# A change to a kernel

A Trainium2 kernel in Tile. Each change is traced through the code before it is run; then its result is given, and at the end why.

## The inputs

From the reference program:

~~~python
D_MODEL = 1024
BATCH = 1
SEQ = 256
DEPTH = 2
DEC_BATCH = 1
DEC_SEQ = 1024
PAST_LEN = 256
GRID_W = 64
N_HEADS = 8
N_KV = 2
HEAD_DIM = 64
GQA_G = N_HEADS // N_KV
ATT_W = N_HEADS * HEAD_DIM
KV_W = N_KV * HEAD_DIM
WINDOW = 128
BLOCK = 128
ROPE_BASE = 10000.0
LRU_W = 512
LRU_BLOCKS = 8
LRU_BD = LRU_W // LRU_BLOCKS
LRU_CONV = 4
LRU_C = 8.0
FNET_GROUPS = 4
FNET_W = 512
FNET_GD = FNET_W // FNET_GROUPS
HY_W = 512
HY_ORDER = 2
HY_CONV = 3
HY_BANDS = 16
HY_EMB = 1 + 2 * HY_BANDS
HY_HID = 64
HY_FILT = 2 * HY_ORDER * HY_W
HY_DECAY_MIN = math.log(100.0) / 1.5
HY_DECAY_MAX = math.log(100.0) / 0.3
EVEN_IN = ATT_W + 2 * KV_W + 2 * LRU_W
EVEN_OUT = ATT_W + LRU_W
ODD_IN = FNET_W + (HY_ORDER + 1) * HY_W
ODD_OUT = FNET_W + HY_W
D_FF = 4 * D_MODEL
N_MOD = 6
N_EVEN = (DEPTH + 1) // 2
N_ODD = DEPTH // 2
EPS = 1e-6
NEG = -1e30
kernel_name = 'hybrid_diffusion_prefix_step'
~~~

The reference program's inputs, by name, type and shape:

~~~text
x_prompt: float32 [1, 256, 1024]
x_sample: float32 [1, 1024, 1024]
c: float32 [1, 1024]
cache_k: float32 [1, 1, 256, 2, 64]
cache_v: float32 [1, 1, 256, 2, 64]
state_lru: float32 [1, 1, 2, 512]
c_ctx: float32 [1024]
mod_w: float32 [2, 1024, 6144]
mod_b: float32 [2, 6144]
norm_mix: float32 [2, 1024]
norm_mlp: float32 [2, 1024]
norm_final: float32 [1024]
mlp_w1: float32 [2, 1024, 4096]
mlp_w2: float32 [2, 4096, 1024]
ev_w_in: float32 [1, 1024, 1792]
ev_w_out: float32 [1, 1024, 1024]
attn_sink: float32 [1, 8]
lru_conv_w: float32 [1, 4, 512]
lru_conv_b: float32 [1, 512]
lru_w_r: float32 [1, 2, 8, 64, 64]
lru_b_r: float32 [1, 2, 512]
lru_w_i: float32 [1, 2, 8, 64, 64]
lru_b_i: float32 [1, 2, 512]
lru_lambda: float32 [1, 2, 512]
od_w_in: float32 [1, 1024, 2048]
od_w_out: float32 [1, 1024, 1024]
hy_conv_w: float32 [1, 3, 1536]
hy_conv_b: float32 [1, 1536]
hy_w1: float32 [1, 33, 64]
hy_b1: float32 [1, 64]
hy_w2: float32 [1, 64, 64]
hy_b2: float32 [1, 64]
hy_w3: float32 [1, 64, 2048]
hy_freq: float32 [1, 2, 64]
hy_log_decay: float32 [1, 2048]
hy_bias: float32 [1, 2, 512]
~~~

## The kernel

This version passes the check below. Parts that the changes do not touch are left out, as marked.

~~~python
import contextlib
import math
import numpy as np
import concourse.bass as bass
from concourse import mybir
F32 = mybir.dt.float32
F32R = mybir.dt.float32r
AF = mybir.ActivationFunctionType
ALU = mybir.AluOpType
AX = mybir.AxisListType
PSUM = bass.MemoryType.PSUM
DRAM = bass.MemoryType.DRAM
D = 1024
LP = 256
LS = 1024
NT = LP + LS
KD = D // 128
CH = [(0, 256, 0), (256, 512, 1), (768, 512, 1)]
HC = [(0, 258), (258, 512), (770, 512)]
HW = 1282
# ... lines 21 to 28 left out
FWD = {0: 0, 4: 1, 1: 2, 2: 5, 3: 8}
INV = {0: 11, 4: 13, 1: 15, 2: 18, 3: 21}
# ... lines 31 to 39 left out
def _dft_tables():
# ... lines 41 to 45 left out
    p0, p4 = ph(0)[:, :128], ph(4)[:, :128]
# ... lines 47 to 74 left out
def _const_arrays():
# ... lines 76 to 95 left out
    for d in range(2):
        for tt in range(10):
            L, t0 = (LS, tt * 128) if tt < 8 else (LP, (tt - 8) * 128)
# ... lines 99 to 106 left out
    cs, sn = np.zeros((64, LS)), np.zeros((64, LS))
# ... lines 108 to 126 left out
def _pack(i):
# ... lines 128 to 142 left out
    o["w1"] = np.stack([tiles(w) for w in A(i["mlp_w1"])])
# ... lines 144 to 146 left out
    cols = [wi[:, 512:640], wi[:, 640:768], wi[:, pr]]
    order = []
    for j in range(4):
        order += [wi[:, 768 + 128 * j:896 + 128 * j], wi[:, 1280 + 128 * j:1408 + 128 * j]]
    o["evi"] = tiles(np.concatenate(order + cols, axis=1))
# ... lines 152 to 192 left out
def f(ap):
    return ap.bitcast(F32)
def build(tc, a, out, dbg=None):
    nc = tc.nc
    V, S, G, T = nc.vector, nc.scalar, nc.gpsimd, nc.tensor
    ld = nc.sync.dma_start
    dbg = dbg or {}
    root = contextlib.ExitStack()
    cp = root.enter_context(tc.tile_pool(name="cp", bufs=1))
    tp = root.enter_context(tc.tile_pool(name="tp", bufs=4))
    wp = root.enter_context(tc.tile_pool(name="wp", bufs=2))
    gp = root.enter_context(tc.tile_pool(name="gp", bufs=SLOTS))
    dp = root.enter_context(tc.tile_pool(name="dp", bufs=1, space=DRAM))
# ... lines 206 to 211 left out
    def slot(name, shape, dt=F32, tag="g"):
        return gp.tile(shape, dt, tag=tag, name=name, bufs=SLOTS if tag == "g" else HSLOTS)
    def tmp(name, shape=(128, 512)):
        return tp.tile(list(shape), F32, tag="t", name=name)
    def bank():
        return psum["b"].tile([128, 512], F32, tag="b", name="pb")
    def tbank():
        return psum["t"].tile([128, 512], F32, tag="t", name="pt")
# ... lines 220 to 231 left out
    ident = const("ident", [128, 128])
# ... lines 233 to 243 left out
    qscr = dp.tile([4, 128, NT], F32, name="qscr")
# ... lines 245 to 251 left out
    def sub(eng, o, x, y):
        eng.tensor_tensor(o, x, y, ALU.subtract)
    def split(src, hi, lo, eng=None):
        S.copy(hi, src)
        sub(eng or V, lo, src, f(hi))
# ... lines 257 to 259 left out
        for (wh, wl), (mh, ml) in seq:
# ... lines 261 to 277 left out
    def modulation_pe(i, bk=tbank, tags=("wr",)):
        mss = []
        n = 0
        for jj in range(2):
            ps = None
            for h in range(2):
                for kk in range(2):
                    w = wp.tile([128, 4, 256], F32, tag=tags[n % len(tags)], name="mw")
                    n += 1
                    ld(w.rearrange("p k c -> p (k c)"), a["mw"][4 * i + 2 * jj + h, kk])
                    if ps is None:
                        ps = bk()
                    for g in range(4):
                        T.matmul(ps[32 * g:32 * g + 32, 256 * h:256 * h + 256], st[:, 4 * kk + g, :], w[:, g, :],
                                 start=(kk == 0), stop=(kk == 1))
                    if len(tags) == 1:
                        yield
            ms = tmp("ms")
            S.copy(ms, ps)
            mss.append(ms)
            if len(tags) > 1:
                yield
        p2 = bk()
        for c in range(8):
            T.matmul(p2[:, 2 * c:2 * c + 2], mss[c // 4][:, 128 * (c % 4):128 * (c % 4) + 128], sel, start=True, stop=True)
        V.tensor_tensor(mod[0][i], p2[:, 0:16].rearrange("p (c s) -> p c s", s=2),
                        mb[:, 0, 8 * i:8 * i + 8].unsqueeze(2).to_broadcast([128, 8, 2]), ALU.add)
    def modulation(l, which):
        for hf in range(2):
            cb = cp.tile([128, 2, 512], F32, tag="cb", name="cb")
            for s_ in range(2):
                ld(cb[:, s_], cscr[s_:s_ + 1, 512 * hf:512 * hf + 512].to_broadcast([128, 512]))
            for i in which:
                for c in range(8):
                    w, j = tmp("mt"), tmp("mj")
                    ld(w, a["mt"][l, i, hf, c // 2, :, 512 * (c % 2):512 * (c % 2) + 512])
                    for s_ in range(2):
                        V.scalar_tensor_tensor(j if s_ == 0 else w, w, 1.0, cb[:, s_], ALU.mult, ALU.mult,
                                               accum_out=macc[:, i, hf, c, s_:s_ + 1])
                    if c % 2:
                        yield
        for i in which:
            m = mod[l][i]
            V.tensor_tensor(m, macc[:, i, 0], macc[:, i, 1], ALU.add)
            V.tensor_tensor(m, m, mb[:, l, 8 * i:8 * i + 8].unsqueeze(2).to_broadcast([128, 8, 2]), ALU.add)
        yield
    def drain(g):
        for _ in g:
            pass
    def pull(g, n=1):
        for _ in range(n):
            next(g, None)
# ... lines 330 to 334 left out
    def load_tab(cls, inv, where):
        t0 = (INV if inv else FWD)[cls]
# ... lines 337 to 347 left out
    def sp2(src, name, eng=None, tag="g"):
        hi, lo = slot(name + "h", [128, 2, 512], F32R, tag), slot(name + "l", [128, 2, 512], F32R, tag)
# ... lines 350 to 370 left out
    def hidden(filler):
# ... lines 372 to 374 left out
        for lay in range(2):
            t1 = slot("sa", [128, NT])
# ... lines 377 to 396 left out
        for d in range(2):
            own, oth = slice(64 * d, 64 * d + 64), slice(64 - 64 * d, 128 - 64 * d)
# ... lines 399 to 441 left out
    def filt_sq(o, q):
        L = 0 if q else 1
        for i, src in enumerate((o.E[q], o.O[q])):
# ... lines 445 to 450 left out
    def filt_stats(o):
        n = o.n
        ps = tbank()
        for L in (1, 0):
            acc = o.acc[L]
            V.tensor_tensor(acc[:, 0], acc[:, 0], acc[:, 1], ALU.add)
            for c in range(4):
                T.matmul(ps[:, 4 * L + c:4 * L + c + 1], acc[:, 0, 128 * c:128 * c + 128], ones[:, 0:1], start=True, stop=True)
        w = tp.tile([128, 4, 8], F32, tag="fv", name="fv", bufs=1)
# ... lines 460 to 462 left out
        V.reciprocal(r, t)
# ... lines 464 to 468 left out
        V.tensor_tensor(bn.rearrange("p (l c) -> p l c", c=4), bn.rearrange("p (l c) -> p l c", c=4),
                        hbias[:, 4 * n:4 * n + 4].unsqueeze(1).to_broadcast([128, 2, 4]), ALU.mult)
        V.tensor_copy(rcol[:, n, 0], r[:, 0:4])
        V.tensor_scalar(rcol[:, n, 1], r[:, 4:8], 4.0, None, ALU.mult)
        pr = tbank()
        T.transpose(pr[0:8, 0:128], bn, ident)
# ... lines 475 to 477 left out
    def filt_out(dst, cls, tab, Ar, Ai, nr):
        for ri in range(2):
            kt = slot("kt", [128, nr, 512])
            for m in range(nr):
                ps = bank()
                fwd_mm(ps, cls, tab, Ar, Ai, ri, m)
                S.copy(kt[:, m, :], ps)
            ld(dst[ri], kt.rearrange("p a b -> p (a b)"))
    def filt_pre(o, odd):
        E = V if o.n else G
        if not odd:
            x = [o.E[q] for q in range(1, 5)]
            t0, t1 = s4("t0"), s4("t1")
            V.tensor_tensor(t0, x[0], x[2], ALU.add)
            V.tensor_tensor(t1, x[1], x[3], ALU.add)
            E.tensor_tensor(x[0], x[0], x[2], ALU.subtract)
            V.tensor_tensor(x[2], t0, t1, ALU.add)
            E.tensor_tensor(x[3], x[3], x[1], ALU.subtract)
            V.tensor_tensor(t0, t0, t1, ALU.subtract)
            o.inp = {0: (x[2], None), 4: (t0, None), 2: (x[0], x[3])}
        else:
            x = [o.O[q] for q in range(1, 5)]
            t0, t1 = s4("t0"), s4("t1")
            E.tensor_tensor(t0, x[3], x[1], ALU.subtract)
            V.tensor_tensor(t1, x[1], x[3], ALU.add)
            V.scalar_tensor_tensor(x[1], t0, -RC, x[0], ALU.mult, ALU.add)
            V.scalar_tensor_tensor(x[3], t1, -RC, x[2], ALU.mult, ALU.subtract)
            V.scalar_tensor_tensor(t0, t0, RC, x[0], ALU.mult, ALU.add)
            V.scalar_tensor_tensor(t1, t1, -RC, x[2], ALU.mult, ALU.add)
            o.inp = {1: (x[1], x[3]), 3: (t0, t1)}
    def filt_s(o, cls):
        r, i = o.inp[cls] if cls < 5 else ((o.O if cls == 9 else o.E)[0], None)
        o.s[cls] = (sp2(r, "ar", None, "h"), sp2(i, "ai", V if o.n else G, "h") if i is not None else None)
# ... lines 511 to 526 left out
    def norm_tile(s, k, x, defer=False):
        sq = slot("nsq", [128, NT], F32, "h" if defer else "g")
        S.activation(sq, x, AF.Square)
        if s.acc is None:
# ... lines 531 to 534 left out
        if s.coef is not None and not defer:
            norm_h(s, k)
    def norm_h(s, k):
        x = s.x[k]
        hi, lo = slot(f"hh{k}", [128, HW], F32R), slot(f"hl{k}", [128, HW], F32R)
        for si, (c0, d0, n) in enumerate(((0, 0, 256), (256, 258, 1024))):
            S.activation(hi[:, d0:d0 + n], x[:, c0:c0 + n], AF.Copy, scale=s.coef[:, k, si:si + 1])
            V.scalar_tensor_tensor(lo[:, d0:d0 + n], x[:, c0:c0 + n], s.coef[:, k, si:si + 1], f(hi[:, d0:d0 + n]), ALU.mult, ALU.subtract)
        split(s.shift[:, k, :], hi[:, 256:258], lo[:, 256:258])
        s.h.append((hi, lo))
    def norm_end(s):
        ps = tbank()
        for t in range(10):
            T.matmul(ps[:, t:t + 1], s.acc[:, 128 * t:128 * t + 128], ones[:, 0:1], start=True, stop=True)
        w = tp.tile([128, 3, 10], F32, tag="nv", name="nv", bufs=2)
        v, r, q = w[:, 0], w[:, 1], w[:, 2]
        V.tensor_scalar(v, ps[:, 0:10], 1.0 / D, EPS, ALU.mult, ALU.add)
        S.activation(r, v, AF.Sqrt)
        V.reciprocal(r, r)
        V.tensor_tensor(q, r, r, ALU.mult)
        V.tensor_tensor(q, q, v, ALU.mult)
        V.tensor_scalar(q, q, -0.5, 1.5, ALU.mult, ALU.add)
        V.tensor_tensor(r, r, q, ALU.mult)
        R = cp.tile([128, NT], F32, tag="R", name="R")
        for c0, N, _ in CH:
            nt, t0 = N // 128, c0 // 128
            dg = tmp("dg", (128, 4, 128))[:, 0:nt]
            V.tensor_tensor(dg, ident.unsqueeze(1).to_broadcast([128, nt, 128]),
                            r[:, t0:t0 + nt].unsqueeze(2).to_broadcast([128, nt, 128]), ALU.mult)
            p2 = tbank()
            T.matmul(p2[:, 0:N], ones, dg.rearrange("p a b -> p (a b)"), start=True, stop=True)
            S.copy(R[:, c0:c0 + N], p2[:, 0:N])
        return R
    def wload(src, n=1024):
        raw = wp.tile([128, 1024], F32, tag="wr", name="wr")[:, 0:n]
        ld(raw, src)
        hi = wp.tile([128, 1024], F32R, tag="wh", name="wh")[:, 0:n]
        lo = wp.tile([128, 1024], F32R, tag="wl", name="wl")[:, 0:n]
        split(raw, hi, lo)
        return hi, lo
    def proj(w, wofs, wstride, hs, cols, nk=8, order=None):
        ps = [bank() for _ in cols]
        order = order or range(nk)
        for ki, k in enumerate(order):
            sl = slice(wofs + wstride * k, wofs + wstride * k + 128)
            for pi, (wi, hi) in enumerate(((0, 0), (0, 1), (1, 0))):
                for c, (c0, N) in enumerate(cols):
                    T.matmul(ps[c][:, 0:N], w[wi][:, sl], hs[k][hi][:, c0:c0 + N],
                             start=(ki == 0 and pi == 0), stop=(ki == nk - 1 and pi == 2))
        return ps
    NC = [(c0, N) for c0, N, _ in CH]
    def bvec(ps):
        b = tp.tile([128, 2], F32, tag="bv", name="bv", bufs=4)
        S.copy(b, ps[0][:, 256:258])
        return b
    def evac(ps, R, dst, bias=True):
        b = bvec(ps)
        for c, (c0, N, s) in enumerate(CH):
            V.tensor_tensor(dst(c0, N), ps[c][:, 0:N], R[:, c0:c0 + N], ALU.mult)
        S.activation(dst(0, 256), dst(0, 256), AF.Identity, bias=b[:, 0:1])
        S.activation(dst(256, 1024), dst(256, 1024), AF.Identity, bias=b[:, 1:2])
    def update(ps, gate, m, xold, xnew):
        for c, (c0, N, s) in enumerate(CH):
            V.scalar_tensor_tensor(xnew[:, c0:c0 + N], ps[c][:, 0:N], gate[:, m, s:s + 1],
                                   xold[:, c0:c0 + N], ALU.mult, ALU.add)
    NH = NT // 2
    HN = [(0, 256), (256, 384)]
    def acc_part(s, m, x, c0, c1, sq, last):
        if m == 0:
            S.activation(s.acc[:, c0:c1], x[:, c0:c1], AF.Square)
        else:
            S.activation(sq, x[:, c0:c1], AF.Square)
            (V if last else G).tensor_tensor(s.acc[:, c0:c1], s.acc[:, c0:c1], sq, ALU.add)
    def rms_part(s, c0, c1, dg):
        nb = (c1 - c0) // 128
        ps = tbank()
        for t in range(nb):
            T.matmul(ps[:, t:t + 1], s.acc[:, c0 + 128 * t:c0 + 128 * t + 128], ones[:, 0:1], start=True, stop=True)
        w = tp.tile([128, 3, 10], F32, tag="nv", name="nv", bufs=2)
# ... lines 614 to 616 left out
        V.reciprocal(r, r)
# ... lines 618 to 622 left out
        V.tensor_tensor(dg.rearrange("p (a b) -> p a b", b=128), ident.unsqueeze(1).to_broadcast([128, nb, 128]),
                        r.unsqueeze(2).to_broadcast([128, nb, 128]), ALU.mult)
        for z in range(0, c1 - c0, 384):
            n = min(384, c1 - c0 - z)
            p2 = bank()
            T.matmul(p2[:, 0:n], ones, dg[:, z:z + n], start=True, stop=True)
            S.copy(s.R[:, c0 + z:c0 + z + n], p2[:, 0:n])
    LO, HI = slice(0, NH), slice(NH, NT)
    PIECES = ((0, 256, 0), (256, NH, 1))
    def mlp_begin(s, xt):
        s.B = {n: [None] * 4 for n in ("11", "21", "T2", "T1", "T3", "22", "T4")}
        s.y = []
        def b_op(n, i, src, sh, tag="g"):
            t = slot(f"B{n}{i}", [128, 2, NH], F32R, tag)
            ps = ((0, NH, sh),) if not isinstance(sh, tuple) else tuple((p0, p1, sh[si]) for p0, p1, si in PIECES)
            for p0, p1, b_ in ps:
                if b_ is None:
                    S.copy(t[:, 0, p0:p1], src[:, p0:p1])
                else:
                    S.activation(t[:, 0, p0:p1], src[:, p0:p1], AF.Identity, bias=b_)
            for p0, p1, b_ in ps:
                if b_ is None:
                    r = V.tensor_tensor(t[:, 1, p0:p1], src[:, p0:p1], f(t[:, 0, p0:p1]), ALU.subtract)
                else:
                    r = V.scalar_tensor_tensor(t[:, 1, p0:p1], src[:, p0:p1], b_, f(t[:, 0, p0:p1]), ALU.add, ALU.subtract)
# ... lines 648 to 660 left out
    def mlp(l, xt, s, filler, nxt, final=False):
        PRE = 2
        R, B, b_op, pair = s.R, s.B, s.b_op, s.pair
        lo, hi = LO, HI
        sh = tp.tile([128, 4, 4], F32, tag="sd", name="sd", bufs=1)
# ... lines 666 to 670 left out
        def after(ins, n):
            return tc.issue_after(ins[-n].ins) if len(ins) >= n else contextlib.nullcontext()
        nw = [0]
        def wtile(src):
            t = wp.tile([128, 2, 512], F32R, tag=("wh", "wl")[nw[0] % 2], name="wt")
            nw[0] += 1
            S.copy(t[:, 0], src)
            sub(V, t[:, 1], src, f(t[:, 0]))
            return t
        def wraw(i):
            r = wp.tile([128, 1024], F32, tag="wr", name="wr")
            ld(r, a["w1"][l, i])
            return r[:, 0:512], r[:, 512:1024]
        def wprep():
            for j in range(16):
# ... lines 686 to 692 left out
                sub(G, a21, a11, a21)
                sub(G, a11, s1, a11)
# ... lines 695 to 697 left out
                sub(G, a12, a12, a11)
                yield wtile(a12)
                yield wtile(a22)
        def product(n, w):
            ps = [bank() for _ in HN]
# ... lines 703 to 758 left out
        for j in range(16):
# ... lines 760 to 777 left out
            G.tensor_tensor(u1[:, hi], t, u1[:, hi], ALU.add)
# ... lines 779 to 786 left out
            pull(filler, 2)
        def urow(r, i, tag):
# ... lines 789 to 791 left out
            split(t, uh, ul, G if i % 2 else V)
# ... lines 793 to 795 left out
        def xin(n):
            while len(xt) < min(n, 8):
                x = slot(f"xm{l}{len(xt)}", [128, NT])
                ld(x, xmid[len(xt)])
                xt.append(x)
        for fc in range(8):
# ... lines 802 to 804 left out
            for cpair in range(4):
                w = wload(a["w2"][l, fc, cpair])
                for c2 in range(2):
                    m = 2 * cpair + c2
                    xin(m + 2)
                    ps = proj(w, 128 * c2, 256, us, NC, nk=4)
# ... lines 811 to 813 left out
                if fc < 7:
                    nus.append(urow(4 * fc + 4 + cpair, cpair, "gh"[(fc + 1) % 2]))
                pull(filler)
            us = nus
        drain(filler)
        if final:
# ... lines 820 to 822 left out
            def finish(c0, c1):
                yield from rms_part(s, c0, c1, slot("dg", [128, c1 - c0]))
# ... lines 825 to 830 left out
            for c0, c1, cols in ((0, 768, ((0, 256, 0), (256, 512, 1))), (768, NT, ((768, 512, 1),))):
                for cpair in range(4):
                    w = wload(a["w2"][l, 7, cpair])
                    for c2 in range(2):
                        m = 2 * cpair + c2
                        ps = proj(w, 128 * c2, 256, us, [c[0:2] for c in cols], nk=4)
                        x = xt[m]
                        for c, (z0, N, si) in enumerate(cols):
                            V.scalar_tensor_tensor(x[:, z0:z0 + N], ps[c][:, 0:N], mod[l][5][:, m, si:si + 1],
                                                   x[:, z0:z0 + N], ALU.mult, ALU.add)
                        acc_part(s, m, x, c0, c1, slot("nsq", [128, c1 - c0]), m == 7)
                    if c0:
                        pull(fin)
                fin = finish(c0, c1)
            drain(fin)
        return xt
    def even_in(s, R, filler):
        hs = s.h
# ... lines 849 to 854 left out
        cb = ws[:, 16:20]
# ... lines 856 to 863 left out
        S.activation(e, e, AF.Exp, scale=-1.0)
        V.tensor_scalar(sg_, e, 2.0, None, ALU.add)
        V.reciprocal(sg_, sg_)
# ... lines 867 to 883 left out
        gw = [slot(f"gw{i}", [128, 2, 512]) for i in range(2)]
        for i in range(2):
            ld(gw[i], a["lrug"][2 * i:2 * i + 2].rearrange("j p c -> p j c"))
        FW = slice(2, 1285)
        def T5(n, tag="g"):
            return slot(n, [128, W2], F32, tag)
        def pc(c0):
            return 2 + c0 if c0 == 0 else 5 + c0
        def pads(t):
            for z0, zn in ((0, 2), (258, 3), (1285, 1)):
                G.memset(t[:, z0:z0 + zn], 0.0)
        def stage_a(j):
            w = wload(a["evi"][2 * j])
            ps = proj(w, 0, 128, hs, HC)
            xp = T5("xp")
            pads(xp)
            evac(ps, R, lambda c0, N: xp[:, pc(c0):pc(c0) + N])
            xc = T5("xc")
            S.activation(xc[:, FW], xp[:, FW], AF.Identity, scale=cw[:, j, 2:3], bias=cb[:, j:j + 1])
            for k, sh in ((0, -2), (1, -1), (3, 1)):
                V.scalar_tensor_tensor(xc[:, FW], xp[:, 2 + sh:1285 + sh], cw[:, j, k:k + 1], xc[:, FW], ALU.mult, ALU.add)
            ld(lscr[j, 0], xc[:, FW])
            step()
            w = wload(a["evi"][2 * j + 1])
            ps = proj(w, 0, 128, hs, HC)
            g = T5("g")
            pads(g)
            evac(ps, R, lambda c0, N: g[:, pc(c0):pc(c0) + N])
            ld(lscr[j, 1], g[:, FW])
            step()
        def stage_b(j, xc, g, banks):
            gt = {}
            for d in range(2):
                for t in range(2):
                    o = T5("gt", "h")
                    G.memset(o[:, 258:261], 0.0)
                    sl = slice((2 * d + t) * 128, (2 * d + t) * 128 + 128)
                    for c0, N, _ in CH:
                        p0 = pc(c0)
                        ps = banks()
                        T.matmul(ps[:, 0:N], gw[j // 2][:, j % 2, sl], xc[:, p0:p0 + N], start=True, stop=True)
                        S.activation(o[:, p0:p0 + N], ps[:, 0:N], AF.Tanh, scale=0.5, bias=(br, bi)[t][:, j, d:d + 1])
                        yield
                    gt[d, t] = o
            tns = []
            for d in range(2):
                r, gi = gt[d, 0], gt[d, 1]
                tn, a2 = T5("tn", "h"), T5("a2", "h")
                S.activation(tn[:, FW], r[:, FW], AF.Tanh, scale=sp3[:, j, d:d + 1], bias=sp3[:, j, d:d + 1])
# ... lines 933 to 939 stand in the diff
                yield
# ... lines 941 to 947 stand in the diff
            G.tensor_tensor(t1[:, FW], t1[:, FW], g[:, FW], ALU.mult)
            yield
            for tn in tns:
                S.activation(tn[:, FW], tn[:, FW], AF.Sqrt, scale=0.25)
            S.activation(t1[:, FW], t1[:, FW], AF.Tanh, scale=math.sqrt(2.0 / math.pi))
            yield
            for d in range(2):
                aa, gi, tn = gt[d, 0], gt[d, 1], tns[d]
                V.tensor_tensor(gi[:, FW], gi[:, FW], tn[:, FW], ALU.mult)
                yield
                for p0, _, N in segs:
                    init = 0.0 if p0 == 2 else h0[:, j, d:d + 1]
# ... lines 960 to 970 stand in the diff
            for p0, c0, N in segs:
                ld(yscr[4 + j, :, c0:c0 + N], t1[:, p0:p0 + N])
            if j == 3:
                ld(out["lru_state"], lst)
            yield
        smask = [(i + 16) % 32 for i in range(32)]
        rope = []
        def roped(t):
            for s0 in (0, 512):
                c0 = 256 + s0
                q = t[:, c0:c0 + 512]
                r1, r2 = tmp("r1"), tmp("r2")
                V.stream_shuffle(r1, q, smask)
                G.tensor_tensor(r1, r1, rope[1][:, s0:s0 + 512], ALU.mult)
                V.tensor_tensor(r2, q, rope[0][:, s0:s0 + 512], ALU.mult)
                G.tensor_tensor(q, r1, r2, ALU.add)
        def qkv(i, dst):
            w = wload(a["evi"][8 + i])
            ps = proj(w, 0, 128, hs, HC)
            evac(ps, R, lambda c0, N: dst[:, c0:c0 + N])
        def lru_all():
            for j in range(4):
                xc = T5("xc", "h")
                ld(xc[:, FW], lscr[j, 0])
                def late(j=j):
                    g = T5("g", "h")
                    ld(g[:, FW], lscr[j, 1])
                    return g
                yield
                yield from stage_b(j, xc, late, tbank)
        la = lru_all()
        live = [False]
        def step():
            pull(filler, 3)
            if live[0]:
                pull(la, LSTEP)
        for j in range(4):
            stage_a(j)
            live[0] = True
        kk = slot("kk", [128, NT])
        qkv(0, kk)
        ld(out["k_state"], kk[:, 0:256])
        step()
        vr = slot("vraw", [128, NT])
        qkv(1, vr)
        step()
        ld(out["v_state"], vr[:, 0:256])
        vt = slot("vt", [128, 10, 128])
        for g0, gn_ in ((0, 4), (4, 4), (8, 2)):
            p = tbank()
            for b in range(gn_):
                T.transpose(p[:, 128 * b:128 * b + 128], vr[:, 128 * (g0 + b):128 * (g0 + b) + 128], ident)
            V.tensor_copy(vt[:, g0:g0 + gn_, :].rearrange("p a b -> p (a b)"), p[:, 0:128 * gn_])
        rope += [slot(f"rope{i}", [128, LS]) for i in range(2)]
        for i in range(2):
            ld(rope[i], a["rope"][:, i, :])
        roped(kk)
        for i in range(4):
            t = slot(f"q{i}", [128, NT])
            qkv(2 + i, t)
# ... lines 1031 to 1054 stand in the diff
                    S.copy(dst[0][o, :], src[own, :])
                    sub(V, dst[1][o, :], src[own, :], f(dst[0][own, :]))
            k2.append(kx)
# ... lines 1058 to 1063 stand in the diff
                return t0, 0, 256, False
            return t0, max(256, t0 - 128), min(NT, t0 + 256), True
        def tps():
            return ps_t.tile([128, 512], F32, tag="t", name="tps")
        o = [None] * 4
        def mods():
            for i in (4, 3):
                for _ in modulation_pe(i, tps, ("wr", "wr", "wh", "wl")):
# ... lines 1072 to 1086 stand in the diff
            tn = tp.tile([128, 16], F32, tag="tn", name="tn", bufs=8)
            mx, negm, ls, rl = tn[:, 0:4], tn[:, 4:6], tn[:, 6:12].rearrange("p (h c) -> p h c", h=2), tn[:, 12:14]
            s = ps_s.tile([128, 2, 512], F32, tag="s", name="s")
            for h in range(2):
                for i in range(2):
                    T.matmul(s[:, h, 0:nw], qs[h][:, t0:t0 + 128], k2[h][i][:, w0:w1], start=(i == 0), stop=(i == 1))
            if ctx:
                sc = ps_c.tile([128, 2, 256], F32, tag="c", name="sc")
                for h in range(2):
                    for i in range(2):
                        T.matmul(sc[:, h], qs[h][:, t0:t0 + 128], c2[h][i], start=(i == 0), stop=(i == 1))
                for do, e0, mi in ((t0 > 256, 0, 0), (t0 + 128 < NT, t0 + 128 - w0, 1)):
                    if do:
                        V.tensor_tensor(s[:, :, e0:e0 + 128], s[:, :, e0:e0 + 128],
                                        mask[:, mi].unsqueeze(1).to_broadcast([128, 2, 128]), ALU.add)
                V.tensor_reduce(mx[:, 2:4], sc, axis=AX.X, op=ALU.max)
            V.tensor_reduce(mx[:, 0:2], s[:, :, 0:nw], axis=AX.X, op=ALU.max)
            if ctx:
                V.tensor_tensor(mx[:, 0:2], mx[:, 0:2], mx[:, 2:4], ALU.max)
            V.scalar_tensor_tensor(negm, mx[:, 0:2], -0.125, nsink[:, 2 * p:2 * p + 2], ALU.mult, ALU.min)
            G.tensor_tensor(ls[:, :, 2], sink[:, 2 * p:2 * p + 2], negm, ALU.add)
            pr = slot("pr", [128, 2, 640])
            for h in range(2):
                S.activation(pr[:, h, 0:nw], s[:, h, 0:nw], AF.Exp, scale=0.125, bias=negm[:, h:h + 1], accum_out=ls[:, h, 0:1])
                if ctx:
                    S.activation(pr[:, h, nw:nw + 256], sc[:, h], AF.Exp, scale=0.125, bias=negm[:, h:h + 1], accum_out=ls[:, h, 1:2])
            S.activation(ls[:, :, 2], ls[:, :, 2], AF.Exp)
            if ctx:
                V.tensor_reduce(rl, ls, axis=AX.X, op=ALU.add)
            else:
                V.tensor_tensor(rl, ls[:, :, 0], ls[:, :, 2], ALU.add)
            V.reciprocal(rl, rl)
            n = nw + (256 if ctx else 0)
            G.tensor_tensor(pr[:, :, 0:n], pr[:, :, 0:n], rl.unsqueeze(2).to_broadcast([128, 2, n]), ALU.mult)
            return pr
        def st2(qb, p, pr):
            t0, w0, w1, ctx = info(qb)
            nw = w1 - w0
            nk = nw // 128 + (2 if ctx else 0)
            ptile = slot("ptile", [128, 2 * nk, 128])
            for g0 in range(0, 2 * nk, 4):
                n = min(4, 2 * nk - g0)
                tp_ = tps()
                for i in range(n):
                    h, x = divmod(g0 + i, nk)
                    T.transpose(tp_[:, 128 * i:128 * i + 128], pr[:, h, 128 * x:128 * x + 128], ident)
                (V.tensor_copy if g0 == 4 else S.copy)(ptile[:, g0:g0 + n, :].rearrange("p a b -> p (a b)"), tp_[:, 0:128 * n])
            return ptile
        def st3(qb, p, ptile):
            t0, w0, w1, ctx = info(qb)
            nw = w1 - w0
            nk = nw // 128 + (2 if ctx else 0)
            ops = tps()
            for x in range(nk):
                for h in range(2):
                    if x < nw // 128:
                        vsl = vt[:, w0 // 128 + x, 64 * h:64 * h + 64]
                    else:
                        vsl = cvt[:, x - nw // 128, 64 * h:64 * h + 64]
                    T.matmul(ops[64 * h:64 * h + 64, 0:128], vsl, ptile[:, h * nk + x, :], start=(x == 0), stop=(x == nk - 1))
            (S.copy if qb % 2 else V.tensor_copy)(o[p][:, t0:t0 + 128], ops[:, 0:128])
# ... lines 1148 to 1154 stand in the diff
                pend.append((qb, p, st1(qb, p, qs)))
                if len(pend) > LAG:
                    x = pend.pop(0)
                    pv.append(x[0:2] + (st2(*x),))
                    if len(pv) > PVLAG:
                        st3(*pv.pop(0))
                pull(mods)
                if qb == 6 and p < 3:
                    nqs = prep(p + 1)
            qs = nqs
        for x in pend:
            pv.append(x[0:2] + (st2(*x),))
            st3(*pv.pop(0))
        for x in pv:
            st3(*x)
        drain(mods)
    def out_proj(wsrc, ys, l, xload, s, order):
        xt = [slot(f"x{l}{m}", [128, NT]) for m in range(8)]
        s.acc = slot("nacc", [128, NT], F32, "h")
        s.R = cp.tile([128, NT], F32, tag="R", name="R")
        prep = iter(())
        for h in range(2):
            for m in range(8):
# ... lines 1178 to 1180 left out
                w = wload(wsrc[m])
                ps = proj(w, 0, 128, ys, [(NH * h + c0, N) for c0, N in HN], order=order)
                for c, (c0, N) in enumerate(HN):
                    z = slice(NH * h + c0, NH * h + c0 + N)
                    si = 1 if h + c else 0
                    V.scalar_tensor_tensor(x[:, z], ps[c][:, 0:N], mod[l][2][:, m, si:si + 1], x[:, z], ALU.mult, ALU.add)
# ... lines 1187 to 1189 left out
                if h:
                    S.activation(x[:, HI], x[:, HI], AF.Copy, scale=s.coef[:, m, 1:2])
                    if m < 2:
                        pull(s.rms)
                    else:
                        if m == 2:
                            prep = mlp_begin(s, xt)
                        pull(prep)
            S.activation(tp.tile([128, 1], F32, tag="dmy", name="dmy", bufs=1), s.acc[:, NH * h:NH * h + 1], AF.Sqrt)
            s.rms = rms_part(s, NH * h, NH * h + NH, sq[:, 1])
        drain(prep)
        return xt
    def odd_in(s, R, vt, h0):
        hs = s.h
# ... lines 1204 to 1206 left out
        for n in range(2):
            for L in range(2):
                i0 = 4 + 4 * n
                sc = rcol[:, n, L].unsqueeze(2)
                V.tensor_tensor(hy2[:, 4 * n:4 * n + 4, L, 0:3], hys[:, 3 * i0:3 * i0 + 12].rearrange("p (i k) -> p i k", k=3),
                                sc.to_broadcast([128, 4, 3]), ALU.mult)
                V.tensor_tensor(hy2[:, 4 * n:4 * n + 4, L, 3], hys[:, 36 + i0:40 + i0], rcol[:, n, L], ALU.mult)
        W2 = 1284
        vt += [s4(f"vt{q}") for q in range(5)]
        for i in list(range(8)) + list(range(12, 16)) + list(range(8, 12)):
            if i == 10:
                pull(h0)
            w = wload(a["odi"][i])
            ps = proj(w, 0, 128, hs, HC)
            if i < 12:
# ... lines 1222 to 1226 left out
                evac(ps, R, lambda c0, N: xp[:, pc(c0):pc(c0) + N])
# ... lines 1228 to 1232 left out
                for p0, p1, cw in parts:
                    S.activation(u[:, p0:p1], xp[:, p0:p1], AF.Identity, scale=cw[1], bias=cw[3])
                    for k, sh in ((0, -1), (2, 1)):
                        V.scalar_tensor_tensor(u[:, p0:p1], xp[:, p0 + sh:p1 + sh], cw[k], u[:, p0:p1], ALU.mult, ALU.add)
            else:
# ... lines 1238 to 1240 left out
                evac(ps, R, lambda c0, N: u[:, c0:c0 + N])
# ... lines 1242 to 1246 left out
            for g0, gn_ in ((0, 2), (2, 4), (6, 4)):
                p = tbank()
                for b in range(gn_):
                    p0 = pc(128 * (g0 + b)) if g0 + b else pc(0)
                    if i < 12 and g0 + b == 1:
                        p0 = 129
                    T.transpose(p[:, 128 * b:128 * b + 128], u[:, p0:p0 + 128], ident)
                pv = p[:, 0:128 * gn_].rearrange("p (a b) -> p a b", b=128)
                if i < 4:
                    for b in range(0, gn_, 2):
                        S.copy(vt[(g0 + b) // 2][:, :, 128 * c:128 * c + 128], pv[:, b:b + 2])
                else:
                    t = tmp("ub", (128, 4, 128))[:, 0:gn_]
                    S.copy(t, pv)
                    ld((x1scr if i < 8 else fscr)[:, g0:g0 + gn_, 128 * c:128 * c + 128], t)
    def hyena(n, vt, Y):
        xp_, x = vt[0], vt[1:]
        bb = s4("bb")
        ld(bb.rearrange("p l c -> p (l c)"), bscr[n:n + 1].rearrange("o l p -> o (l p)").to_broadcast([128, 1024]))
# ... lines 1266 to 1268 left out
        def kload():
# ... lines 1270 to 1278 left out
            if cls == 0:
                k3 = slot("k3", [128, 512], F32, "h")
                S.copy(k3, k[:, 0])
# ... lines 1282 to 1284 left out
        def kprod(ps, m, P):
            kr, ki, k3 = kq.pop(0)
            t1, t2 = s4("kp1", "h"), s4("kp2", "h")
# ... lines 1288 to 1345 left out
        def inv(cls, tab, P, o, emit):
# ... lines 1347 to 1355 left out
            for b in range(2):
# ... lines 1357 to 1363 left out
                else:
                    for c2 in range(2):
                        cs = slice(256 * b + 128 * c2, 256 * b + 128 * c2 + 128)
# ... lines 1367 to 1379 left out
        def C(cls):
# ... lines 1381 to 1400 left out
            else:
                hr, hi = acc["hr"], acc["hi"]
# ... lines 1403 to 1465 left out
    def fnet():
# ... lines 1467 to 1474 left out
        t0, t1 = s4("ft0"), s4("ft1")
# ... lines 1476 to 1487 left out
        def f1(ct):
            cs = slice(128 * ct, 128 * ct + 128)
            def sq(g, tb):
                return [((g[0][:, b, cs], g[1][:, b, cs]), (tb[:, 0, 256 * b:256 * b + 256], tb[:, 1, 256 * b:256 * b + 256])) for b in range(2)]
            pa = bank()
# ... lines 1493 to 1512 left out
        def f2(ct, xh, xl):
            pu = bank()
            mm3(pu, [(fe_w(0), (xh[:, 0:512], xl[:, 0:512]))])
            pv = bank()
            mm3(pv, [(fe_w(1), (xh[:, 512:1024], xl[:, 512:1024]))])
            pq = bank()
# ... lines 1519 to 1523 left out
            S.copy(u[:, 0:512], pu)
            S.copy(u[:, 512:640], pq[:, 0:128])
# ... lines 1526 to 1530 left out
            pm(yS[:, 4:512:4], yS[:, 1020:512:-4], u[:, 1:128], pv[:, 1:128])
            pm(yS[:, 2:514:4], yS[:, 1022:510:-4], u[:, 128:256], pv[:, 128:256])
            pm(yS[:, 1:1024:4], yS[:, 1023::-4], u[:, 256:512], pv[:, 256:512])
            pm(y[:, 1:128], y[:, 255:128:-1], u[:, 513:640], pq[:, 129:256])
            S.copy(yS[:, 0:1], u[:, 0:1])
            S.copy(yS[:, 512:513], pq[:, 256:257])
            S.copy(y[:, 0:1], u[:, 512:513])
            S.copy(y[:, 128:129], pq[:, 258:259])
# ... lines 1539 to 1546 left out
    def split_all(src, nm):
        r = []
        for j in range(4):
            h, l = slot(f"{nm}h{j}", [128, NT], F32R), slot(f"{nm}l{j}", [128, NT], F32R)
            split(src[j], h, l, G if j % 2 else V)
            r.append((h, l))
        return r
    def dump(name, ts, cols=None):
# ... lines 1555 to 1557 left out
    with root:
        open_banks()
        def mods_pe():
            for i in (1, 0, 2):
                yield from modulation_pe(i)
        fill = mods_pe()
        fa = filt_begin(0)
        hst, ntn = hidden(fill)
# ... lines 1566 to 1579 left out
        for _ in gen(fa):
            pull(fill, 3)
        drain(fill)
        fb = filt_begin(1)
        gb = gen(fb)
        n0 = norm_begin(mkcoef("cf0", 0, 1, 0), mod[0][0])
        nk = [0]
        def xnorm(n):
            for k in range(nk[0], nk[0] + n):
                x = slot("x0", [128, NT])
                ld(x, a["x"][k])
                norm_tile(n0, k, x)
            nk[0] += n
        def dft(o, fill):
# ... lines 1594 to 1599 left out
            fill(0)
# ... lines 1601 to 1605 left out
            fill(1)
            filt_s(o, 1)
            filt_k(o, 2, 2)
            fill(2)
            filt_s(o, 3)
            filt_k(o, 1, 1)
            fill(3)
            filt_k(o, 3, 3)
            fill(4)
        pull(gb)
        def fa_fill(i):
            if i == 0:
                filt_stats(fa)
            pull(gb, (1, 1, 1, 2, 0)[i])
        def fb_fill(i):
            xnorm((1, 2, 2, 2, 1)[i])
            if i == 2:
                filt_stats(fb)
# ... lines 1624 to 1634 stand in the diff
            t = slot("yraw", [128, NT])
            ld(t, yscr[k])
            ys[k] = (slot(f"yh{k}", [128, NT], F32R), slot(f"yl{k}", [128, NT], F32R))
            split(t, *ys[k], G if k % 2 else V)
        dump("ya", [f(t[0]) for t in ys[:4]])
        dump("yl", [f(t[0]) for t in ys[4:]])
        n1 = norm_begin(mkcoef("cf1", 0, 4, 2), mod[0][3])
        xt = out_proj(a["evo"], ys, 0, lambda m: a["x"][m], n1, [4, 5, 6, 7, 0, 1, 2, 3])
        dump("xm0", xt)
        n2 = norm_begin(None, None)
        n2.coef, n2.shift = cp.tile([128, 8, 2], F32, name="cf2"), mod[1][0]
        def fill2():
            yield from modulation(0, (5,))
            yield from modulation(1, (1, 0, 2, 4, 3, 5))
            V.tensor_scalar(n2.coef, mod[1][1], 1.0, None, ALU.add)
            V.tensor_tensor(n2.coef, n2.coef, gn[:, 1].unsqueeze(2).to_broadcast([128, 8, 2]), ALU.mult)
# ... lines 1651 to 1654 left out
        vt, Y = [], []
        h0 = hyena(0, vt, Y)
        odd_in(n2, norm_end(n2), vt, h0)
        fn = fnet()
        pull(h0, 4)
        pull(fn)
        drain(h0)
        pull(fn)
# ... lines 1663 to 1665 left out
        pull(fn)
        for _ in range(3):
            pull(h1)
            pull(fn)
        drain(fn)
        drain(h1)
        Y = Y1
        ysf = []
        for k in range(4):
            t = slot("yraw", [128, NT])
            ld(t, yscr[k])
            ysf.append((slot(f"fyh{k}", [128, NT], F32R), slot(f"fyl{k}", [128, NT], F32R)))
            split(t, *ysf[k], G if k % 2 else V)
# ... lines 1679 to 1692 left out
def kernel(**inputs):
    import concourse.bacc as _bacc
    import concourse.tile as _tile
    from concourse.bass_utils import run_bass_kernel_spmd as _run
# ... lines 1697 to 1709 left out
    y = r["out_y_dram"].reshape(D, NT).T
    ks = r["out_k_state_dram"].T.reshape(1, 1, 256, 2, 64)
    vs = r["out_v_state_dram"].T.reshape(1, 1, 256, 2, 64)
# ... lines 1713 to 1715 left out
~~~

## The check

Each version is built for the chip and then run in the instruction-level simulator with its race detector on. The run must end, and the outputs must be finite and agree with the reference within bounds. A version can fail by a data race, a semaphore race, a deadlock, NaN or inf, wrong values, a read of memory that it has not written, or a refusal by the build. The simulator fills memory that was never written with NaN and refuses most reads of bytes that still belong to an earlier tile. Tile gives a tile its slot at its first write; tiles of one tag take their slots in the order in which the code first writes them, while other ready work may be reordered; a deadlock over slots is found when the kernel is built. The race detector takes semaphore waits and drains, with what follows from them, as order. Queue order serves between TensorE's matmuls and transposes, except in the row-tile case below; on another engine it does not order a compute instruction's write after an earlier compute instruction's read, whatever the distance. It also counts as data races, when nothing orders them, two engines on one PSUM bank and 32-partition quadrant, reads included; two matmuls from different row tiles of one tiling mode into one bank and quadrant; and two Pool instructions in which different Q7 cores both read or both write the same 16 partitions, the cores being counted from each operand's start partition. A wait on an engine's compute instruction covers its earlier compute instructions. Most reads of SBUF or PSUM bytes last written under another tensor's name are refused, padding included.

## Change 1, to the kernel above

~~~diff
--- before.py
+++ after.py
@@ -933,7 +933,7 @@
                 S.activation(r[:, FW], r[:, FW], AF.Exp, scale=nsp3[:, j, d:d + 1], bias=nsp3[:, j, d:d + 1])
                 yield
                 V.scalar_tensor_tensor(gi[:, FW], gi[:, FW], 1.0, xc[:, FW], ALU.add, ALU.mult)
-                G.tensor_tensor(a2[:, FW], r[:, FW], r[:, FW], ALU.mult)
+                S.activation(a2[:, FW], r[:, FW], AF.Square)
                 yield
                 V.scalar_tensor_tensor(tn[:, FW], a2[:, FW], 1.0, tn[:, FW], ALU.add, ALU.mult)
                 tns.append(tn)
@@ -941,7 +941,7 @@
             if callable(g):
                 g = g()
             t1 = T5("t1", "h")
-            G.tensor_tensor(t1[:, FW], g[:, FW], g[:, FW], ALU.mult)
+            S.activation(t1[:, FW], g[:, FW], AF.Square)
             yield
             V.tensor_scalar(t1[:, FW], t1[:, FW], 0.044715, 1.0, ALU.mult, ALU.add)
             yield
@@ -960,11 +960,10 @@
                     sl = slice(p0, p0 + N) if d == 0 else slice(p0 + N - 1, p0 - 1, -1)
                     V.tensor_tensor_scan(tn[:, sl], aa[:, sl], gi[:, sl], init, ALU.mult, ALU.add)
                     if p0 == 2:
-                        e = 1 if d else p0 + N - 1
                         e = p0 if d else p0 + N - 1
                         V.tensor_copy(lst[:, d, j:j + 1], tn[:, e:e + 1])
                 yield
-            G.tensor_tensor(tns[0][:, FW], tns[0][:, FW], tns[1][:, FW], ALU.add)
+            V.tensor_tensor(tns[0][:, FW], tns[0][:, FW], tns[1][:, FW], ALU.add)
             V.scalar_tensor_tensor(t1[:, FW], t1[:, FW], 1.0, g[:, FW], ALU.add, ALU.mult)
             yield
             V.scalar_tensor_tensor(t1[:, FW], t1[:, FW], 0.5, tns[0][:, FW], ALU.mult, ALU.mult)
@@ -1031,24 +1030,36 @@
             roped(t)
             ld(qscr[i], t)
             step()
-        drain(la)
-        return kk, vt
+            if i == 2:
+                drain(la)
+                at = kprep(kk)
+                at.append(prep(0, "h"))
+        return vt, at
     LSTEP = 13
     LAG = 3
     PVLAG = 1
-    def attention(kk, vt, ps_s, ps_c, ps_t):
-        cs = slot("cs", [128, 2, 512])
+    def prep(p, tag="g"):
+        q = slot("q", [128, NT])
+        ld(q, qscr[p])
+        qs = [slot(f"qs{h}", [128, NT], F32R, tag) for h in range(2)]
+        for h in range(2):
+            own, oth = slice(64 * h, 64 * h + 64), slice(64 - 64 * h, 128 - 64 * h)
+            S.copy(qs[h][own], q[own])
+            sub(V, qs[h][oth], q[own], f(qs[h][own]))
+        return qs
+    def kprep(kk):
+        cs = slot("cs", [128, 2, 512], F32, "h")
         ck, cvt = cs[:, 0, 0:256], cs[:, 0, 256:512].rearrange("p (a b) -> p a b", a=2)
         mask, sink = cs[:, 1, 0:256].rearrange("p (a b) -> p a b", a=2), cs[:, 1, 256:264]
         ld(ck, a["ck"])
         ld(cvt, a["cv"])
         ld(mask, a["mask"])
         ld(sink, a["sink"].to_broadcast([128, 8]))
-        c2t = slot("c2t", [128, 2, 2, 256], F32R)
+        c2t = slot("c2t", [128, 2, 2, 256], F32R, "h")
         k2, c2 = [], []
         for g in range(2):
             own, oth = slice(64 * g, 64 * g + 64), slice(64 - 64 * g, 128 - 64 * g)
-            kx = [slot(f"k2{x}{g}", [128, NT], F32R) for x in "hl"]
+            kx = [slot(f"k2{x}{g}", [128, NT], F32R, "h") for x in "hl"]
             cx = [c2t[:, g, x] for x in range(2)]
             for src, dst in ((kk, kx), (ck, cx)):
                 for o in (own, oth):
@@ -1058,6 +1069,9 @@
             c2.append(cx)
         nsink = cs[:, 1, 264:272]
         V.tensor_scalar(nsink, sink, -1.0, None, ALU.mult)
+        return [k2, c2, cvt, mask, sink, nsink]
+    def attention(vt, at, ps_s, ps_c, ps_t):
+        k2, c2, cvt, mask, sink, nsink, qs = at
         def info(qb):
             t0 = qb * 128
             if qb < 2:
@@ -1072,15 +1086,6 @@
                     for _ in range(5):
                         yield
         mods = mods()
-        def prep(p):
-            q = slot("q", [128, NT])
-            ld(q, qscr[p])
-            qs = [slot(f"qs{h}", [128, NT], F32R) for h in range(2)]
-            for h in range(2):
-                own, oth = slice(64 * h, 64 * h + 64), slice(64 - 64 * h, 128 - 64 * h)
-                S.copy(qs[h][own], q[own])
-                sub(V, qs[h][oth], q[own], f(qs[h][own]))
-            return qs
         def st1(qb, p, qs):
             t0, w0, w1, ctx = info(qb)
             nw = w1 - w0
@@ -1148,7 +1153,6 @@
             if qb == 9:
                 ld(yscr[p], o[p])
         pend, pv = [], []
-        qs = prep(0)
         for p in range(4):
             o[p] = slot("o", [128, NT])
             for qb in range(10):
@@ -1624,11 +1628,11 @@
         dft(fa, fa_fill)
         dft(fb, fb_fill)
         fill = iter(())
-        kk, vt = even_in(n0, norm_end(n0), fill)
+        vt, at_ = even_in(n0, norm_end(n0), fill)
         drain(fill)
         psum["st"].close()
         with contextlib.ExitStack() as at:
-            attention(kk, vt, *[at.enter_context(tc.tile_pool(name=f"pa{i}", bufs=2, space=PSUM)) for i in range(3)])
+            attention(vt, at_, *[at.enter_context(tc.tile_pool(name=f"pa{i}", bufs=2, space=PSUM)) for i in range(3)])
         open_banks()
         ys = [None] * 8
         for k in (4, 5, 6, 7, 0, 1, 2, 3):
~~~

### Trace

1. The diff, hunk by hunk.
 - Hunk 1: `a2 = r*r` moves from Pool to a ScalarE `AF.Square`; tag "h" tiles, columns `FW` = 2:1285.
 - Hunk 2: `t1 = g*g` moves the same way.
 - Hunk 3: a dead `e = 1 ...` line goes, and the sum of `tns[0]` and `tns[1]` moves from Pool to VectorE.
 - Hunk 4: after `i == 2`, `drain(la)`, `kprep(kk)` and `prep(0, "h")` run inside `even_in`, which returns `vt, at`. `prep` and `kprep` become functions of `build`. `cs`, `c2t`, the four `k2` tiles and the first two `qs` move from tag "g" to "h".
 - Hunks 5 to 8: `attention` unpacks `at`, its local `prep` and `qs = prep(0)` go, and the caller passes `at_`.

2. Hunk 1: who writes `r` before it is squared? `G.memset(o[:, 258:261], 0.0)` fills the gap. The `Tanh` calls write `pc(0)`=2 to 258, 261 to 773 and 773 to 1285. Together these cover 2:1285. `r` is then rewritten by `AF.Exp` over `FW` on the same engine, and Tile tracks that dependence. The consumer `V.scalar_tensor_tensor(tn..., a2..., 1.0, tn...)` reads `a2[:, FW]`, exactly what Square wrote. Scale and bias default to 1 and 0, so the value is r². Operands are fp32 in SBUF, legal for ScalarE. The first-write order in "h" stays tn, then a2.

3. Hunk 2: `g` is loaded by `ld(g[:, FW], lscr[j, 1])`, full width, from a row that stage_a stored from `g[:, FW]` after `pads(g)` and `evac`. `t1[:, FW]` is then written by ScalarE and rewritten by `V.tensor_scalar`, followed by the unchanged Pool multiply. Does the removal of a Pool instruction remove an ordering that others leaned on? The multiply reads `t1` after VectorE and `g` after the DMA, and Tile issues both waits from the access history. Square itself waits on the same DMA. Nothing depended on the Pool square except through `t1`.

4. Hunk 3: `e` is overwritten on the next line in both versions, so `lst` takes column `p0` for d=1 and `p0+N-1` for d=0 as before. The sum reads `tns[0]` and `tns[1]`, both last written by VectorE: scans over the `segs`, and `tn` over all of `FW` by the earlier Square-root, so gap columns are present too. The output coincides exactly with its first input. The Trainium skill's VectorE page says the DRAIN does not make a same-engine read after write safe. Tile's per-instruction hook tracks that read after write and emits the semaphore. Both inputs start at partition 0, so the two-quadrant hang does not apply.

5. Hunk 4, names. Is `prep` or `kprep` bound when `even_in` runs? Both are `def`s in `build` before `with root:`, and `even_in` is called inside that block, so the closures resolve. `out_proj` has its own local `prep`, which does not touch the outer one. `at` is assigned at i=2 of `range(4)`, so the return finds it. Its length is 6 from `kprep` plus 1, and `attention` unpacks seven names: `k2, c2, cvt, mask, sink, nsink, qs`. These match in order.

6. Draining at i=2, then `step()` at i=3: `pull(la, LSTEP)` calls `next(g, None)` on an exhausted generator and returns None. All four `stage_b` calls, including `ld(out["lru_state"], lst)` at j=3, have been emitted by then. Its banks come from `tbank`, and `psum["st"].close()` comes only after `even_in` returns. No PSUM is used by `kprep` or `prep`.

7. Data for the moved work. `kk` is written in full by `qkv(0, kk)` and rotated by `roped(kk)` before the i loop, so `kprep` sees final values. `ld(q, qscr[0])` needs row 0, stored at i=0 by `ld(qscr[i], t)`. The row is a DRAM tile, so Tile orders the load after the store. Row 3 is written after, and is read only by `prep(3)` within attention.

8. Are all bytes of the moved tiles written under their names? Each kx receives hi and lo for both `own` and `oth`, which covers 128 partitions and 1280 columns. `dst[0][own]` is written on the first pass, before the `oth` subtract reads it. In `c2t` each g and x half is filled likewise, 256 columns. `cs[:, 1, 0:264]` is loaded, 264:272 is written as `nsink`, and nothing reads beyond. `qs[0]` gets hi in 0:64 and lo in 64:128, and `qs[1]` the reverse. The lo subtract's two inputs both start at `own`, one quadrant.

9. Slot size of "h": `kx` and `qs` take 1280·4 = 5120 bytes, and `cs` and `c2t` take 4096. `T5(n, "h")` tiles have `W2` ≥ 1286 columns, since `pads` writes column 1285, so at least 5144 bytes. The tag does not grow.

10. Slot count: can "h" deadlock? After the drain, eight tiles must be live together: cs, c2t, four k2, two qs. `stage_b`'s earlier tiles are all released by instructions already emitted, none of which waits on `kprep`. `HSLOTS` is in left-out lines. The passing `stage_b` keeps four gt, two tn, g and t1 close together (eight), with a2 and xc beside them, so at least about eight slots are plausible, though the printed lines do not prove it. No "h" tile is requested during i=3 or attention. Later `prep` calls use the default "g", and `nacc` in `out_proj` comes after attention's last read.

11. Slot count of "g": one extra `q` arrives while 16 `hh/hl` tiles live. At i=2 live tiles are 16, `silu`, kk, vt, two ropes, t and q: 23. At i=0 of the passing code they were 16, `silu`, `lrus`, kk, vt, two ropes and t: 23. `lrus` is no longer needed by then, so the peak does not rise. In attention the tag carries eight fewer tiles at the start.

12. Attention proper: `qs` is used for p=0. `nqs = prep(p + 1)` at qb=6 allocates in "g". At p=3 `qs = nqs` repeats an old name and is unused afterwards. Reads of `k2` and `c2` by TensorE wait on their ScalarE and VectorE writers through Tile, though these now lie before the PSUM pools open. For the slot of `cs`, the sync-queue loads emitted by `kprep` wait on releases from `la`, whose own loads precede them, so no cycle forms through that slot.

13. Weighing: values, coverage and names all close. The riskiest new access is the set of eight long-lived "h" tiles, closed because `stage_b` is emitted in full before `kprep(kk)`, with only the unseen `HSLOTS` left open. A pass is expected, with a slot deadlock as the remaining possibility.

Verdict before the run: it passes the check (chance of passing: 86 in 100).

### Result

The version passed the check.

## Why change 1 passed

A near version deadlocked:

~~~text
DeadlockException: Deadlock detected!
Tile cb_4351 (needed by I-4352, InstDMACopy from kernel.py::309) is waiting for a slot of tag 'cb' (without tag= or offset=, a tile's tag is its name) of pool 'cp' (bufs=1); all of that tag's slots are held by cb_3477.
Tile qs1_3326 (needed by I-3329, InstTensorCopy from kernel.py::1068) is waiting for a slot of tag 'h' of pool 'gp' (bufs=8); all of that tag's slots are held by c2t_3303, cs_3296, k2h0_3304, k2h1_3314, k2l0_3305, k2l1_3315, mr_3299, qs0_3325.
[cut]
~~~

From that version to this one (the hunks that bear on the fault; 12 others are left out):

~~~diff
--- before.py
+++ after.py
@@ -1043,24 +1029,17 @@
             qkv(2 + i, t)
             roped(t)
-            if i:
-                ld(qscr[i], t)
-            else:
-                q0 = t
+            ld(qscr[i], t)
             step()
-            if i == PREP:
+            if i == 2:
                 drain(la)
                 at = kprep(kk)
-                at.append(prep(0, "h", q0))
+                at.append(prep(0, "h"))
         return vt, at
-    LSTEP = 4
-    GMOD = 2
-    PREP = 2
-    EVG = G
+    LSTEP = 13
     LAG = 3
     PVLAG = 1
-    def prep(p, tag="g", q=None):
-        if q is None:
-            q = slot("q", [128, NT])
-            ld(q, qscr[p])
+    def prep(p, tag="g"):
+        q = slot("q", [128, NT])
+        ld(q, qscr[p])
         qs = [slot(f"qs{h}", [128, NT], F32R, tag) for h in range(2)]
         for h in range(2):
@@ -1072,10 +1051,8 @@
         cs = slot("cs", [128, 2, 512], F32, "h")
         ck, cvt = cs[:, 0, 0:256], cs[:, 0, 256:512].rearrange("p (a b) -> p a b", a=2)
-        sink = cs[:, 1, 256:264]
+        mask, sink = cs[:, 1, 0:256].rearrange("p (a b) -> p a b", a=2), cs[:, 1, 256:264]
         ld(ck, a["ck"])
         ld(cvt, a["cv"])
-        mr = slot("mr", [128, 3, 128], F32R, "h")
-        G.dma_start(mr[:, 0:2], a["mask"])
-        S.copy(mr[:, 2], ident)
+        ld(mask, a["mask"])
         ld(sink, a["sink"].to_broadcast([128, 8]))
         c2t = slot("c2t", [128, 2, 2, 256], F32R, "h")
@@ -1093,7 +1070,7 @@
         nsink = cs[:, 1, 264:272]
         V.tensor_scalar(nsink, sink, -1.0, None, ALU.mult)
-        return [k2, c2, cvt, mr, sink, nsink]
+        return [k2, c2, cvt, mask, sink, nsink]
     def attention(vt, at, ps_s, ps_c, ps_t):
-        k2, c2, cvt, mr, sink, nsink, qs = at
+        k2, c2, cvt, mask, sink, nsink, qs = at
         def info(qb):
             t0 = qb * 128
@@ -1104,5 +1081,10 @@
             return ps_t.tile([128, 512], F32, tag="t", name="tps")
         o = [None] * 4
-        mods = modulation(0, (4, 3))
+        def mods():
+            for i in (4, 3):
+                for _ in modulation_pe(i, tps, ("wr", "wr", "wh", "wl")):
+                    for _ in range(5):
+                        yield
+        mods = mods()
         def st1(qb, p, qs):
             t0, w0, w1, ctx = info(qb)
~~~

The easiest place to break was the slot count of tag "h". `stage_b` is emitted in full before `kprep(kk)`, so its tiles can be released. Eight "h" tiles must then live together into attention: `cs`, `c2t`, four `k2` tiles and two `qs`.

The near version's message gives `bufs=8` for tag 'h' of pool 'gp' and lists its holders: c2t, cs, k2h0, k2h1, k2l0, k2l1, mr and qs0. `qs1` is the ninth and waits for ever. The differing line is `mr = slot("mr", [128, 3, 128], F32R, "h")`, which `kprep` returns and `attention` unpacks; its reads there are not printed. Here the mask is a view inside `cs`: `mask, sink = cs[:, 1, 0:256]...`, and `return [k2, c2, cvt, mask, sink, nsink]` keeps no further tile. The eighth request, `qs1`, therefore gets the last slot.

The rule comes from the message together with Tile's tag rule: tiles of one tag share `bufs` slots, and a tile gets one at its first write. The message also shows `cb_4351` waiting behind `cb_3477`. That probably belongs to the near version's `mods = modulation(0, (4, 3))`; it is likely a consequence, but the message is cut there.

On a chip. No chip run of this version is shown, and a pass in the simulator leaves that open.

The trace in hindsight. Step 10 decided it: it counted the eight long-lived tiles correctly but left `HSLOTS` open, because that line is left out.

Step 10, "with a2 and xc beside them": the last reads of both stand before `g` is loaded.

Step 4, "both last written by VectorE": the gap columns 258 to 260, which `pads` treats as padding, were last written by ScalarE's `AF.Sqrt`, assuming the left-out `segs` skips them. Also in step 4, "in both versions": only the old code overwrites `e`, and the new code assigns it once, to the same value.

The near version's message gives eight slots, and the pass settles that they suffice.

To carry over. When long-lived tiles move to a tag with few slots, count every tile that must live at once against `bufs`, and use the number of the tag's tiles that must live at once in the passing code as a lower bound where the constant is not printed.
